# A change to a kernel

A Trainium2 kernel in Tile. Each change is traced through the code before it is run; then its result is given, and at the end why.

## The inputs

From the reference program:

~~~python
D_MODEL = 1024
BATCH = 1
SEQ = 128
DEPTH = 1
DEC_BATCH = 1
DEC_SEQ = 512
PAST_LEN = 128
GRID_W = 64
HEAD_DIM = 64
H_A = 8
H_B = 8
KV_B = 2
G_B = H_B // KV_B
W_A = H_A * HEAD_DIM
W_B = H_B * HEAD_DIM
KV_W_B = KV_B * HEAD_DIM
MIX_WIDTH = W_A + W_B
IN_WIDTH = 3 * W_A + W_B + 2 * KV_W_B
NA_ROWS = 8
NA_COLS = 16
SWA_WINDOW = 128
BLOCK = 128
D_FF = 2816
ROPE_THETA = 10000.0
EPS = 1e-6
NEG_INF = -1e30
kernel_name = 'hybrid_natten_swa_diffusion_step'
_first_inputs = setup_inputs
_narrow_inputs = setup_inputs
~~~

The reference program's inputs, by name, type and shape:

~~~text
x_prompt: float32 [1, 128, 1024]
x_sample: float32 [1, 512, 1024]
cache_a_k: float32 [1, 1, 128, 8, 64]
cache_a_v: float32 [1, 1, 128, 8, 64]
cache_b_k: float32 [1, 1, 128, 2, 64]
cache_b_v: float32 [1, 1, 128, 2, 64]
c: float32 [1, 1024]
c_ctx: float32 [1024]
w_mod: float32 [1, 1024, 6144]
b_mod: float32 [1, 6144]
g_mix_pre: float32 [1, 1024]
g_mix_post: float32 [1, 1024]
g_ffn_pre: float32 [1, 1024]
g_ffn_post: float32 [1, 1024]
w_in: float32 [1, 1024, 2304]
rpb_a: float32 [1, 8, 15, 31]
sink_b: float32 [1, 2, 4]
g_grp_a: float32 [1, 512]
g_grp_b: float32 [1, 512]
w_out: float32 [1, 1024, 1024]
w_up: float32 [1, 1024, 5632]
conv_w: float32 [1, 3, 5632]
conv_b: float32 [1, 5632]
w_down: float32 [1, 2816, 1024]
~~~

## The kernel

This version passes the check below. Parts that the changes do not touch are left out, as marked.

~~~python
from contextlib import ExitStack
import concourse.bass as bass
import concourse.tile as tile
from concourse import mybir
from concourse._compat import with_exitstack
from concourse.masks import make_identity
F32 = mybir.dt.float32
F32R = mybir.dt.float32r
ACTF = mybir.ActivationFunctionType
ALU = mybir.AluOpType
AX = mybir.AxisListType
D = 1024
KD = 8
T = 640
# ... lines 15 to 17 left out
EPS = 1e-6
NEG = -8e30
NU = 10
@with_exitstack
def trunk_kernel(
# ... lines 23 to 25 left out
    w_mod, b_mod, g_mix_pre, g_mix_post, g_ffn_pre, g_ffn_post, w_in, rpb_a, sink_b,
# ... lines 27 to 29 left out
):
# ... lines 31 to 45 left out
    wout = w_out[0]
    wup = w_up[0]
    wdn = w_down[0]
    cp_ = ctx.enter_context(tc.tile_pool(name="const", bufs=1))
    up_ = ctx.enter_context(tc.tile_pool(name="u", bufs=NU))
    ws_ = ctx.enter_context(tc.tile_pool(name="ws", bufs=2))
    wr_ = ctx.enter_context(tc.tile_pool(name="wr", bufs=2))
    pp_ = ctx.enter_context(tc.tile_pool(name="p", bufs=4))
# ... lines 54 to 61 stand in the diff
    pst = ctx.enter_context(tc.tile_pool(name="pst", bufs=2, space=bass.MemoryType.PSUM))
    pso = ctx.enter_context(tc.tile_pool(name="pso", bufs=2, space=bass.MemoryType.PSUM))
    def const(shape, name, dt=F32):
        return cp_.tile(shape, dt, tag=name, name=name)
    def U(shape, name, dt=F32):
        return up_.tile(shape, dt, tag="u", name=name)
    def WS(shape, name):
        return ws_.tile(shape, F32, tag="ws", name=name)
    def PB(shape, name, dt=F32):
# ... lines 71 to 76 stand in the diff
        return pt_.tile(shape, dt, tag="pt", name=name)
    def SM(shape, name):
        return sm_.tile(shape, F32, tag="sm", name=name)
    PSB = {"g": psg, "s": pss, "t": pst, "o": pso}
    def PS(kind, name):
        return PSB[kind].tile([128, 512], F32, tag=kind, name=name)
    def f(ap):
        return ap.bitcast(F32)
    def act(out, in_, func=ACTF.Copy, **kw):
        return nc.scalar.activation(out=out, in_=in_, func=func, **kw)
    def tt(out, a, b, op, eng=None):
        return (eng or nc.vector).tensor_tensor(out=out, in0=a, in1=b, op=op)
    def ts(out, a, s1, s2, op0, op1=None, eng=None):
        e = eng or nc.vector
        if op1 is None:
            return e.tensor_scalar(out=out, in0=a, scalar1=s1, scalar2=None, op0=op0)
        return e.tensor_scalar(out=out, in0=a, scalar1=s1, scalar2=s2, op0=op0, op1=op1)
    def stt(out, a, s, b, op0, op1):
        return nc.vector.scalar_tensor_tensor(out=out, in0=a, scalar=s, in1=b, op0=op0, op1=op1)
    def split(hi, lo, src):
        act(hi, src)
        tt(lo, src, f(hi), ALU.subtract)
    def mm(out, l, r, start, stop, **kw):
        return nc.tensor.matmul(out, l, r, start=start, stop=stop, skip_group_check=True, **kw)
    def mm3(out, lh, ll, rh, rl, start, stop):
        mm(out, lh, rh, start, False)
        mm(out, lh, rl, False, False)
        mm(out, ll, rh, False, stop)
    ident = const([128, 128], "ident")
    sel = const([128, 2], "sel")
    T1 = const([128, 88], "T1")
    T2 = const([128, 176], "T2")
    cpad = const([128, KD, 32], "cpad")
    G1 = const([128, KD, 2], "G1")
    S1 = const([128, KD, 2], "S1")
    G2 = const([128, KD, 2], "G2")
    S2 = const([128, KD, 2], "S2")
    ones = const([128, 2], "ones")
    nhalf = const([128, 1], "nhalf")
    sink = const([128, 8], "sink")
# ... lines 117 to 122 stand in the diff
        ts(v, ss, 1.0 / n, EPS, ALU.mult, ALU.add, eng=nc.gpsimd)
        r = SM([128, 1], name + "r")
        tt(r, v, nhalf, ALU.pow, eng=nc.gpsimd)
        return r
# ... lines 127 to 137 stand in the diff
            nc.sync.dma_start(out=xt[t][jj * 64:jj * 64 + 64, :], in_=xsj[2 * t + jj])
    nc.sync.dma_start(out=xt[4], in_=xp)
    for src, o, n in (
        (b_mod[0].rearrange("(a b) -> a b", b=128), W_MODT, 48),
        (g_mix_pre[0].rearrange("(a b) -> a b", b=128), W_GM, 8),
        (g_ffn_pre[0].rearrange("(a b) -> a b", b=128), W_GF, 8),
        (g_grp_a[0].rearrange("(a b) -> a b", b=128), W_GA, 4),
    ):
        nc.scalar.dma_start(out=rows1[o:o + n, :], in_=src)
    for kv in range(2):
        nc.scalar.dma_start(
            out=rows1[W_GB:W_GB + 4, kv * 64:kv * 64 + 64],
            in_=g_grp_b[0].rearrange("(kv g d) -> kv g d", kv=2, g=4)[kv],
# ... lines 151 to 154 left out
    def load_wm(st):
        for i, o in enumerate((0, D)):
            t = U([128, KD, 256], f"wm{st}_{i}")
            nc.sync.dma_start(
                out=t, in_=wmod[:, o + st * 256:o + st * 256 + 256].rearrange("(k p) f -> p k f", p=128))
            wm[st, i] = t
    def load_vw(st):
        w = WS([128, 2, 512], "vw")
# ... lines 163 to 204 stand in the diff
    for t_, o in ((0, W_CC), (1, W_C)):
        act(cpad[:, :, t_], T1[:, o:o + 8], ACTF.Silu)
    xnT = [U([128, 4, T], f"xnT{i}") for i in range(2)]
    for t in range(5):
        junk = wr_.tile([128, D], F32R, tag="wh", name="junk")
        ss = SM([128, 1], "ssx")
        act(junk, xt[t], ACTF.Square, accum_out=ss)
        r = rstd(ss, D, "rx")
        ts(xt[t], xt[t], r, None, ALU.mult)
    for k in range(KD):
        ps = PS("t", "pxs")
        for t in range(4):
            nc.tensor.transpose(ps[:, t * 128:t * 128 + 128], xt[t][:, k * 128:k * 128 + 128], ident)
# ... lines 218 to 221 left out
        if k % 4 == 3:
            kb = k // 4
            ps = PS("t", "pxp")
            for i in range(4):
                kk = kb * 4 + i
                nc.tensor.transpose(ps[:, i * 128:i * 128 + 128], xt[4][:, kk * 128:kk * 128 + 128], ident)
# ... lines 228 to 240 left out
        ps_ = PS(kind, "pscol")
# ... lines 242 to 260 left out
    for st in range(4):
# ... lines 262 to 266 left out
        kb = st // 2
# ... lines 268 to 270 left out
        for k in (2 * st, 2 * st + 1):
            kk = k % 4
            hf = QT([128, T], "hf")
            ts(hf[:, 0:512], xnT[kb][:, kk, 0:512], G1[:, k, 1:2], S1[:, k, 1:2], ALU.mult, ALU.add)
            ts(hf[:, 512:640], xnT[kb][:, kk, 512:640], G1[:, k, 0:1], S1[:, k, 0:1], ALU.mult, ALU.add)
            split(hH[kb][:, kk, :], hL[kb][:, kk, :], hf)
        k2 = slice(2 * st, 2 * st + 2)
        kk2 = slice(2 * st - 4 * kb, 2 * st - 4 * kb + 2)
# ... lines 279 to 283 left out
        split(wh, wl, vw[st])
        if st == 0:
            pv_ = [PS(kd, "psv") for kd in ("g", "g", "o", "s", "t")]
        for k in (2 * st, 2 * st + 1):
            for t, sl in ((0, slice(512, 640)), (2, slice(64, 192)), (3, slice(192, 320)), (4, slice(320, 448)), (1, None)):
                l_ = (hxH[:, k, :], hxL[:, k, :]) if t == 1 else (hh(k, 0, sl), hh(k, 1, sl))
                mm3(pv_[t], l_[0], l_[1], wh[:, k % 2, :], wl[:, k % 2, :], k == 0, k == KD - 1)
    Vt = [U([128, 5, 4, 2, 64], f"V{i}", F32R) for i in range(2)]
    for t in range(5):
        for i in range(2):
            src = pv_[t][:, i * 256:i * 256 + 256].rearrange("p (h d) -> p h d", d=64)
            split(Vt[i][:, t, :, 0, :], Vt[i][:, t, :, 1, :], src)
        if t == 0:
            vo = FP([128, 512], "vo")
# ... lines 298 to 322 stand in the diff
            nc.sync.dma_start(out=dst, in_=src)
        wh = wr_.tile([128, KD, 128], F32R, tag="wh", name="wh")
        wl = wr_.tile([128, KD, 128], F32R, tag="wl", name="wl")
        split(wh, wl, w)
        return wh, wl
    def wcol(src, f0):
        return lambda w: [(w, src[:, f0:f0 + 128].rearrange("(k p) f -> p k f", p=128))]
    def wcol_qb(g):
        return lambda w: [
            (w[:, :, kv * 64:kv * 64 + 64],
             win[:, 1536 + kv * 256 + g * 64:1536 + kv * 256 + g * 64 + 64].rearrange("(k p) f -> p k f", p=128))
            for kv in range(2)
        ]
    def tgemm(w, ch):
        wh, wl = w
        ps_ = PS("g", "psg")
        s_ = slice(ch * 320, ch * 320 + 320)
        for k in range(KD):
            mm3(ps_[:, 0:320], wh[:, k, :], wl[:, k, :], hh(k, 0, s_), hh(k, 1, s_), k == 0, k == KD - 1)
            yield 0.41
        return ps_
    RW = [slice(0, 64), slice(64, 128)]
    def put_q(q, do, src, view=lambda x: x):
        n = src.shape[-1] if len(src.shape) == 2 else None
        for e in range(2):
            own, oth = RW[e], RW[1 - e]
            act(view(q[own, e, :])[:, do] if n is None else q[own, e, do:do + n], src[own])
# ... lines 350 to 356 left out
    def put_k(kt, do, src, view=lambda x: x):
# ... lines 358 to 364 left out
    def scores(ps_, q, e, qs, kt, ks, W, po=0):
        own = RW[e]
        mm(ps_[:, po:po + W], q[:, e, qs], kt[:, e, ks:ks + W], True, False)
        mm(ps_[:, po:po + W], q[own, 2, qs], kt[own, e, ks:ks + W], False, True)
    def k_ctx(kt, src, step, cnt):
        for e in range(2):
            def dst(rows):
# ... lines 372 to 376 left out
    def prompt_k_out(kp, pt, dst):
        nc.tensor.transpose(pt[:, 128:256], kp, ident)
        ko = FP([128, 128], "ko")
# ... lines 380 to 382 left out
    def qk_gen(p):
# ... lines 384 to 388 left out
        ps_ = yield from tgemm(w, 0)
        put_q(q, 0, ps_[:, 0:320])
        w2 = wtile(wcol(win, 512 + p * 128))
        ps_ = yield from tgemm(w, 1)
        put_q(q, 320, ps_[:, 0:320])
        ku = U([128, 2576], f"k{p}", F32R)
        kt = ku[:, 0:2304].rearrange("p (e c) -> p e c", e=2)
        vc = ku[:, 2304:2560].rearrange("p (h s d) -> p h s d", h=2, s=2)
        split(vc[:, :, 0, :], vc[:, :, 1, :], cc[:, 1].rearrange("p (h d) -> p h d", h=2))
        ps_ = yield from tgemm(w2, 0)
        put_k(kt, 128, ps_[:, 0:320])
        put_k(kt, 576, ps_[:, 192:320])
        ps_ = yield from tgemm(w2, 1)
        put_k(kt, 704, ps_[:, 0:192])
        put_k(kt, 1024, ps_[:, 192:320])
        nc.vector.tensor_copy(cc[:, 2], ps_[:, 192:320])
        pt = PS("g", "pst")
        nc.tensor.transpose(pt[:, 0:128], cc[:, 0], ident)
        k_ctx(kt, pt[:, 0:128], 448, 3)
        prompt_k_out(cc[:, 2], pt, nak[:, p * 128:p * 128 + 128])
        QK[p] = (q, kt, vc)
        yield 0.22
    def soft1(ps_, W, tab, init):
        pb = PB([128, 512], "P")
        nm = SM([128, 1], "nm")
        nc.vector.tensor_tensor_reduce(
            out=pb[:, 0:W], in0=ps_[:, 0:W], in1=tab, scale=-0.125, scalar=init,
            op0=ALU.add, op1=ALU.min, accum_out=nm)
# ... lines 417 to 519 stand in the diff
            scores(ps_, q, e, slice(512, 640), kt, ko, 128)
            hv.append(ps_)
        yield
        mx = SM([128, 2], "mx")
        for e in range(2):
            nc.vector.tensor_reduce(out=mx[:, e:e + 1], in_=hv[e][:, 0:128], axis=AX.X, op=ALU.max)
        nm = SM([128, 2], "nm2")
        ts(nm, mx, -0.125, None, ALU.mult)
        if sk is not None:
            tt(nm, nm, nsink[:, sk:sk + 5:4], ALU.min)
        pb = PB([128, 512], "P")
        sm = SM([128, 2], "sm2")
        for e in range(2):
            act(pb[:, e * 128:e * 128 + 128], hv[e][:, 0:128], ACTF.Exp, scale=0.125,
                bias=nm[:, e:e + 1], accum_out=sm[:, e:e + 1])
        if sk is not None:
            es = SM([128, 2], "es2")
            tt(es, nm, sink[:, sk:sk + 5:4], ALU.add)
            act(es, es, ACTF.Exp)
            tt(sm, sm, es, ALU.add)
        yield
        rc = SM([128, 2], "rc2")
        nc.vector.reciprocal(out=rc, in_=sm)
        for e in range(2):
            ts(pb[:, e * 128:e * 128 + 128], pb[:, e * 128:e * 128 + 128], rc[:, e:e + 1], None, ALU.mult)
        yield
        pst_ = PS("t", "psT")
# ... lines 547 to 580 stand in the diff
            w = WS([128, 2, 512], "wms")
            nc.sync.dma_start(
                out=w, in_=wmod[i * 256:i * 256 + 256, fb * 512:fb * 512 + 512].rearrange("(k p) f -> p k f", p=128))
            for j in range(2):
                k = 2 * i + j
                g = k % 4
                nc.tensor.matmul(
                    ps_[32 * g:32 * g + 32, :], cpad[:, k, :], w[:, j, :],
                    start=(k < 4), stop=(k >= 4), tile_position=(0, 32 * g), skip_group_check=True,
                )
            yield 0.9
        m = ada_sb(ps_)
        if out is not None:
            out.append(m)
# ... lines 595 to 600 left out
        yield 0.5
    fill = []
    def fill_run(us, last=None):
        while fill and us > 0:
            try:
                us -= next(fill[0][1])
            except StopIteration:
# ... lines 608 to 616 stand in the diff
            pj, pf = self.prev if self.prev else (None, None)
            if pj:
# ... lines 619 to 636 stand in the diff
    def run_jobs(jobs, us, at=None):
        for n, (job, fin) in enumerate(jobs):
            if at is not None and n == 3:
                at()
            pipe.slot(job, fin, us)
    cs = kvU = kbt = vb1 = vb2 = None
    def vbt(t, kv):
        return (vb1 if t < 3 else vb2)[:, t % 3, kv, :]
    def put_vb(t, src):
        d = (vb1 if t < 3 else vb2)[:, t % 3, :, :].rearrange("p h (s d) -> p h s d", s=2)
        split(d[:, :, 0, :], d[:, :, 1, :], src.rearrange("p (h d) -> p h d", h=2))
    def rope(pss_, put):
        mask = [i ^ 16 for i in range(32)]
        for src, o, n in ((pss_[0][:, 0:320], 0, 320), (pss_[1][:, 0:192], 320, 192)):
            rx = FP([128, 2, 320], "rx")
            x_, sh = rx[:, 0, 0:n], rx[:, 1, 0:n]
            tt(x_, src, cs[:, 0, o:o + n], ALU.mult)
            nc.vector.stream_shuffle(sh, src, mask)
            tt(sh, sh, cs[:, 1, o:o + n], ALU.mult)
            tt(x_, x_, sh, ALU.add)
            put(slice(o // 64, (o + n) // 64), x_.rearrange("p (j r c) -> p j r c", r=8, c=8))
    def sview(c0):
        return lambda t: t[:, c0:c0 + 512].rearrange("p (r j c) -> p j r c", j=8, r=8)
    def kb_gen():
        nonlocal cs, kvU, kbt, vb1, vb2
        cs = PT([128, 2, 512], "cs")
        nc.sync.dma_start(out=cs, in_=rope_cs.rearrange("a p t -> p a t"))
        kvU = U([128, 2576], "kvU", F32R)
        kbt = kvU[:, 0:1792].rearrange("p (e c) -> p e c", e=2)
# ... lines 666 to 668 left out
        p0 = yield from tgemm(w, 0)
        p1 = yield from tgemm(w, 1)
# ... lines 671 to 678 left out
        pt = PS("g", "pstb")
# ... lines 680 to 684 left out
    def vb_gen():
        w = wtile(wcol(win, 2176))
        vbT = FP([128, T], "vbT")
        p0 = yield from tgemm(w, 0)
        vv = jview(vbT[:, 0:512])
        act(vv[:, 0:5], p0[:, 0:320].rearrange("p (j r c) -> p j r c", j=5, r=8))
        p1 = yield from tgemm(w, 1)
        act(vv[:, 5:8], p1[:, 0:192].rearrange("p (j r c) -> p j r c", j=3, r=8))
        act(vbT[:, 512:640], p1[:, 192:320])
        pt = PS("g", "pstb")
        for t in range(4):
            nc.tensor.transpose(pt[:, t * 128:t * 128 + 128], vbT[:, t * 128:t * 128 + 128], ident)
        for t in range(4):
            put_vb(1 + t, pt[:, t * 128:t * 128 + 128])
        pt = PS("g", "pstb")
        nc.tensor.transpose(pt[:, 0:128], vbT[:, 512:640], ident)
        put_vb(0, pt[:, 0:128])
        vbo = FP([128, 128], "vbo")
        nc.vector.tensor_copy(vbo, pt[:, 0:128])
        nc.scalar.dma_start(out=nbv, in_=vbo)
        yield 0.5
    QB = {}
    def qb_gen(g):
        q = QT([128, 3, T], f"qb{g}", F32R)
        w = wtile(wcol_qb(g))
        p0 = yield from tgemm(w, 0)
        p1 = yield from tgemm(w, 1)
        put_q(q, 512, p1[:, 192:320])
        rope((p0, p1), lambda js, x_: put_q(q, js, x_, sview(0)))
# ... lines 714 to 770 stand in the diff
        if kv == 0:
            return alloc_pt(kv)
# ... lines 773 to 779 stand in the diff
        if p == 0:
            oaH = U([128, 4, T], "oaH", F32R)
            oaL = U([128, 4, T], "oaL", F32R)
        if p < 3:
            fill.append((f"qk{p + 1}", qk_gen(p + 1)))
            us = 13.4 / 9
        else:
            fill.append(("kb", kb_gen()))
# ... lines 788 to 799 stand in the diff
        L = U([128, 4, 512], name + "L", F32R)
        for i in range(2):
            w = WS([128, 2, 512], "wo")
            fs = slice(half * 512, half * 512 + 512)
            if grp == 0:
                nc.sync.dma_start(
                    out=w, in_=wout[i * 256:i * 256 + 256, fs].rearrange("(k p) f -> p k f", p=128))
            else:
                for kv in range(2):
                    r0 = 512 + kv * 256 + i * 128
                    nc.sync.dma_start(
                        out=w[kv * 64:kv * 64 + 64], in_=wout[r0:r0 + 128, fs].rearrange("(k p) f -> p k f", p=64))
            for j in range(2):
                kk = 2 * i + j
                gcol = T1[:, (W_GB if grp else W_GA) + kk:(W_GB if grp else W_GA) + kk + 1]
                act(H[:, kk, :], w[:, j, :], scale=gcol)
                stt(L[:, kk, :], w[:, j, :], gcol, f(H[:, kk, :]), ALU.mult, ALU.subtract)
        return H, L
    def wa_gen(half):
        H, L = load_wo(0, half, f"wa{half}")
        for t in range(5):
            if half == 0:
                Y.append(PT([128, D], f"Y{t}"))
            ps_ = PS("g", "psya")
            sl = slice(t * 128, t * 128 + 128)
            for k in range(4):
                mm3(ps_, oaH[:, k, sl], oaL[:, k, sl], H[:, k, :], L[:, k, :], k == 0, k == 3)
                yield 0.65
            act(Y[t][:, half * 512:half * 512 + 512], ps_, scale=rA[:, t:t + 1])
    wm1 = PT([128, 512], "wm1")
    nc.scalar.dma_start(out=wm1, in_=wmask_c[:, 0:512])
    wm2 = PT([128, 640], "wm2")
    nc.scalar.dma_start(out=wm2, in_=wmask_c[:, 512:1152])
    KB = [(0, 384), (0, 512), (256, 512), (384, 384)]
# ... lines 834 to 843 stand in the diff
        if g < 3:
            fill.append((f"qb{g + 1}", qb_gen(g + 1)))
            fill.append((f"ada{6 + g}", ada_gen(6 + g)))
            us = 10.5 / 9
        else:
            fill.append(("ada9", ada_gen(9)))
            fill.append(("wa0", wa_gen(0)))
# ... lines 851 to 857 stand in the diff
    pipe.slot(None, None, 2.0)
# ... lines 859 to 865 stand in the diff
        nc.sync.dma_start(out=sb, in_=sel_c[:, 2:258])
        for i in range(2):
            ms = []
            for _ in ada_gen(fb0 + i, ms):
                pass
            bg = WS([128, 2, 512], "bg")
            nc.sync.dma_start(
                out=bg[:, 0], in_=b_mod[0, (fb0 + i) * 512:(fb0 + i) * 512 + 512].unsqueeze(0).to_broadcast([128, 512]))
            nc.sync.dma_start(out=bg[:, 1], in_=gpost[0, i * 512:i * 512 + 512].unsqueeze(0).to_broadcast([128, 512]))
            for t_ in range(2):
                ps_ = PS("s", "psgt")
                nc.tensor.matmul(ps_, sb[:, 128 * t_:128 + 128 * t_], ms[0], start=True, stop=True)
                o_ = gg[t_][:, i * 512:i * 512 + 512]
                tt(o_, ps_, bg[:, 0], ALU.add)
                tt(o_, o_, bg[:, 1], ALU.mult)
# ... lines 881 to 889 left out
    for t in range(5):
        sl = slice(t * 128, t * 128 + 128)
        ss2 = SM([128, 2], "ssy")
        for half in range(2):
            H, L = wb[half]
# ... lines 895 to 903 left out
        ss = SM([128, 1], "ssyt")
# ... lines 905 to 914 left out
        for kb in range(2):
            pt = PS("t", "psh2")
# ... lines 917 to 920 left out
            for kk in range(4):
                k = kb * 4 + kk
                ks = slice(kk * 128, kk * 128 + 128)
# ... lines 924 to 939 left out
    for fi in range(NF):
# ... lines 941 to 945 left out
        for gv in range(2):
# ... lines 947 to 950 left out
            for ch in range(2):
# ... lines 952 to 956 left out
                o_ = cvt[:, c0:c0 + n - 2]
# ... lines 958 to 969 left out
    for half in range(2):
# ... lines 971 to 973 left out
        def down(t, wk, f0, j):
            aH, aL = ah[f0 // 4]
# ... lines 976 to 978 left out
        def fin(t):
            if half == 0:
                nc.vector.tensor_copy(y0[t], pd[t])
                jk = PB([128, 512], "jk2")
                act(jk, pd[t], ACTF.Square, accum_out=ssd[0][t])
                return
            jk = PB([128, 512], "jk2")
            act(jk, pd[t], ACTF.Square, accum_out=ssd[1][t])
            ss = SM([128, 1], "ssdt")
            tt(ss, ssd[0][t], ssd[1][t], ALU.add, eng=nc.gpsimd)
            r = rstd(ss, D, "rd")
            g_ = gg2[0 if t == 0 else 1]
            stt(y0[t], y0[t], r, g_[:, 0:512], ALU.mult, ALU.mult)
            tt(Y[t][:, 0:512], y0[t], Y[t][:, 0:512], ALU.add)
            yb = PB([128, 512], "yb")
            stt(yb, pd[t], r, g_[:, 512:1024], ALU.mult, ALU.mult)
            tt(Y[t][:, 512:1024], yb, Y[t][:, 512:1024], ALU.add)
            nc.sync.dma_start(out=(yp if t == 0 else ys[(t - 1) * 128:t * 128, :]), in_=Y[t])
# ... lines 997 to 1018 left out
def _consts():
# ... lines 1020 to 1037 left out
    L = np.where(k >= q, 0.0, NEG).astype(np.float32)
    H = np.where(k <= q, 0.0, NEG).astype(np.float32)
# ... lines 1040 to 1053 left out
def kernel(**inputs):
# ... lines 1055 to 1062 left out
    for name in _INS + _CONST:
        a = _np.ascontiguousarray(consts[name] if name in consts else inputs[name])
        arrays[f"in_{name}_dram"] = a
        args.append(nc.dram_tensor(f"in_{name}_dram", a.shape, _mybir.dt.from_np(a.dtype), kind="ExternalInput").ap())
    for i, (shape, dtype) in enumerate(_OUTS):
        dt = _mybir.dt.from_np(_np.dtype(dtype))
        args.append(nc.dram_tensor(f"out_{i}_dram", shape, dt, kind="ExternalOutput").ap())
# ... lines 1070 to 1073 left out
~~~

## The check

Each version is built for the chip and then run in the instruction-level simulator with its race detector on. The run must end, and the outputs must be finite and agree with the reference within bounds. A version can fail by a data race, a semaphore race, a deadlock, NaN or inf, wrong values, a read of memory that it has not written, or a refusal by the build. The simulator fills memory that was never written with NaN and refuses most reads of bytes that still belong to an earlier tile. Tile gives a tile its slot at its first write; tiles of one tag take their slots in the order in which the code first writes them, while other ready work may be reordered; a deadlock over slots is found when the kernel is built.

## Change 1, to the kernel above

~~~diff
--- before.py
+++ after.py
@@ -54,8 +54,8 @@
     fp_ = ctx.enter_context(tc.tile_pool(name="fp", bufs=2))
     qp_ = ctx.enter_context(tc.tile_pool(name="q", bufs=2))
     pt_ = ctx.enter_context(tc.tile_pool(name="pt", bufs=12))
-    sm_ = ctx.enter_context(tc.tile_pool(name="sm", bufs=40))
-    sq_ = ctx.enter_context(tc.tile_pool(name="sq", bufs=1))
+    sm_ = ctx.enter_context(tc.tile_pool(name="sm", bufs=24))
+    tr_ = ctx.enter_context(tc.tile_pool(name="tr", bufs=2))
     dr_ = ctx.enter_context(tc.tile_pool(name="dr", bufs=1, space=bass.MemoryType.DRAM))
     psg = ctx.enter_context(tc.tile_pool(name="psg", bufs=2, space=bass.MemoryType.PSUM))
     pss = ctx.enter_context(tc.tile_pool(name="pss", bufs=2, space=bass.MemoryType.PSUM))
@@ -71,6 +71,8 @@
         return pp_.tile(shape, dt, tag="p", name=name)
     def FP(shape, name, dt=F32):
         return fp_.tile(shape, dt, tag="fp", name=name)
+    def TR(shape, name):
+        return tr_.tile(shape, F32, tag="tr", name=name)
     def QT(shape, name, dt=F32):
         return qp_.tile(shape, dt, tag="q", name=name)
     def PT(shape, name, dt=F32):
@@ -117,6 +119,8 @@
     nsink = const([128, 8], "nsink")
     rA = const([128, 5], "rA")
     rB = const([128, 5], "rB")
+    ssA = const([128, 5], "ssA")
+    ssB = const([128, 5], "ssB")
     W_MODT, W_C, W_CC, W_GM, W_GF, W_GA, W_GB = 0, 48, 56, 64, 72, 80, 84
     def rstd(ss, n, name):
         v = SM([128, 1], name + "v")
@@ -127,11 +131,28 @@
     make_identity(nc, ident)
     nc.vector.memset(ones, 1.0)
     nc.vector.memset(nhalf, -0.5)
+    nc.vector.memset(ssA, 0.0)
+    nc.vector.memset(ssB, 0.0)
     nc.vector.memset(cpad, 0.0)
     rows1 = FP([128, 128], "rows1")
     nc.scalar.dma_start(out=rows1[W_CC:W_CC + 8, :], in_=c_ctx.rearrange("(a b) -> a b", b=128))
     nc.scalar.dma_start(out=rows1[W_C:W_C + 8, :], in_=c[0].rearrange("(a b) -> a b", b=128))
+    rp_ = QT([8, 1920], "rp")
+    rp = rp_[:, 0:465].rearrange("p (a w) -> p a w", a=15)
+    nc.scalar.dma_start(out=rp, in_=rpb_a[0])
+    nc.scalar.dma_start(
+        out=sink, in_=sink_b[0].rearrange("a b -> (a b)").unsqueeze(0).to_broadcast([128, 8]))
     xt = [PT([128, D], f"xs{t}") for t in range(5)]
+    PW = 48
+    rpx = rp_[:, 465:465 + 1440].rearrange("p (v a w) -> p v a w", v=2, a=15)
+    nc.gpsimd.memset(rp_[:, 465:465 + 1440], NEG)
+    def rev(ap, o, n):
+        return bass.AP(tensor=ap.tensor, offset=ap.offset + 14 * 31 + o, ap=[list(ap.ap[0]), [-31, 15], [1, n]])
+    ts(rpx[:, 0, :, 15:31], rev(rp, 7, 16), 8.0, None, ALU.mult)
+    ts(rpx[:, 1, :, 8:39], rev(rp, 0, 31), 8.0, None, ALU.mult)
+    ts(nsink, sink, -1.0, None, ALU.mult, eng=nc.gpsimd)
+    scr = dr_.tile([2, 16, 120, PW], F32, name="scr")
+    ftab = dr_.tile([2, 16, 120 * 32], F32, name="ftab")
     xsj = xs.rearrange("(r j c) d -> j r c d", r=8, j=8, c=8)
     for t in range(4):
         for jj in range(2):
@@ -163,42 +184,40 @@
         nc.sync.dma_start(
             out=w, in_=win[st * 256:st * 256 + 256, 1024:1536].rearrange("(k p) f -> p k f", p=128))
         vw[st] = w
-    for fn, st in ((load_wm, 0), (load_vw, 0), (load_wm, 1), (load_vw, 1), (load_wm, 2), (load_wm, 3), (load_vw, 2), (load_vw, 3)):
-        fn(st)
-    PW = 48
-    rp_ = PT([120, 128], "rp")
-    rp = rp_[:, 0:32]
-    nc.gpsimd.dma_start(out=rp[:, 0:31], in_=rpb_a[0].rearrange("h r c -> (h r) c"))
-    rpx = rp_[:, 32:128].rearrange("p (v w) -> p v w", v=2)
-    nc.gpsimd.memset(rpx, NEG)
-    ts(rpx[:, 0, 15:31], rp[:, 7:23], 8.0, None, ALU.mult, eng=nc.gpsimd)
-    ts(rpx[:, 1, 8:39], rp[:, 0:31], 8.0, None, ALU.mult, eng=nc.gpsimd)
-    scr = dr_.tile([2, 16, 120, PW], F32, name="scr")
-    ftab = dr_.tile([2, 16, 120 * 32], F32, name="ftab")
-    for v in range(2):
-        nc.gpsimd.dma_start(
-            out=scr[v].rearrange("q a w -> a q w"),
-            in_=rpx[:, v, :].unsqueeze(1).to_broadcast([120, 16, PW]),
-        )
-    for v in range(2):
-        sv = scr[v, 0]
-        nc.gpsimd.dma_start(
-            out=ftab[v].rearrange("q (a k) -> q a k", k=32),
-            in_=bass.AP(tensor=sv.tensor, offset=sv.offset + 15, ap=[[120 * PW - 1, 16], [PW, 120], [1, 32]]),
-        )
-    traw = [[PT([128, 4, 256], f"traw{v}{i}") for i in range(2)] for v in range(2)]
-    for i in range(2):
+    def load_scr():
         for v in range(2):
-            for r in range(8):
-                for jj in range(2):
-                    (nc.gpsimd if v else nc.sync).dma_start(
-                        out=traw[v][i][jj * 64 + r * 8:jj * 64 + r * 8 + 8, :, :],
-                        in_=ftab[v].rearrange("q (h x) -> q h x", h=8)[
-                            jj * 8:jj * 8 + 8, i * 4:i * 4 + 4, (7 - r) * 32:(7 - r) * 32 + 256],
-                    )
-    nc.gpsimd.dma_start(
-        out=sink, in_=sink_b[0].rearrange("a b -> (a b)").unsqueeze(0).to_broadcast([128, 8]))
-    ts(nsink, sink, -1.0, None, ALU.mult, eng=nc.gpsimd)
+            nc.sync.dma_start(
+                out=scr[v].rearrange("q (h a) w -> h q (a w)", h=8),
+                in_=rp_[:, 465 + 720 * v:1185 + 720 * v].unsqueeze(1).to_broadcast([8, 16, 720]),
+            )
+    def load_ftab():
+        for v in range(2):
+            sv = scr[v, 0]
+            nc.sync.dma_start(
+                out=ftab[v].rearrange("q (a k) -> q a k", k=32),
+                in_=bass.AP(tensor=sv.tensor, offset=sv.offset + 15, ap=[[120 * PW - 1, 16], [PW, 120], [1, 32]]),
+            )
+    traw = {}
+    def load_traw(h):
+        traw[h] = t = TR([128, 2, 256], f"traw{h}")
+        for v in range(2):
+            for jj in range(2):
+                fv = ftab[v]
+                nc.sync.dma_start(
+                    out=t[jj * 64:jj * 64 + 64, v, :],
+                    in_=bass.AP(tensor=fv.tensor, offset=fv.offset + jj * 8 * 3840 + h * 480,
+                                ap=[[32, 8], [3840, 8], [1, 256]]))
+    load_scr()
+    for st in range(2):
+        load_wm(st)
+        load_vw(st)
+    load_ftab()
+    load_wm(2)
+    load_wm(3)
+    load_traw(0)
+    load_traw(1)
+    load_vw(2)
+    load_vw(3)
     ps = PS("s", "psr1")
     nc.tensor.transpose(ps[:, 0:88], rows1[0:88, :], ident[0:88, 0:88])
     nc.vector.tensor_copy(T1, ps[:, 0:88])
@@ -298,25 +317,29 @@
             nc.vector.tensor_copy(vo, pv_[0])
             nc.scalar.dma_start(out=nav, in_=vo)
     tabs = {}
-    def make_tab(h):
+    def tab_ops(h, perm_engs):
         tb = tabs[h] = PT([128, 896], f"tab{h}")
+        tr = traw[h]
         g = nc.gpsimd
-        def perm(dst, v, j0, nj, p0, p1):
-            g.tensor_copy(
-                dst.rearrange("p (j r c) -> p j r c", r=8, c=8),
-                traw[v][h // 4][p0:p1, h % 4, :].rearrange("p (r j c) -> p j r c", r=8, j=4)[:, j0:j0 + nj],
-            )
-        g.memset(tb[0:64, 832:896], NEG)
-        g.memset(tb[64:128, 0:64], NEG)
-        g.memset(tb[:, 192:320], 0.0)
-        g.memset(tb[:, 576:704], 0.0)
-        perm(tb[:, 320:576], 0, 0, 4, 0, 128)
-        perm(tb[0:64, 0:192], 0, 0, 3, 0, 64)
-        perm(tb[64:128, 64:192], 1, 1, 2, 64, 128)
-        perm(tb[0:64, 704:832], 1, 1, 2, 0, 64)
-        perm(tb[64:128, 704:896], 0, 1, 3, 64, 128)
-    for h in range(4):
-        make_tab(h)
+        def perm(n, o, v, j0, nj, p0, p1):
+            b_ = tr[p0:p1, v, :]
+            src = bass.AP(tensor=b_.tensor, offset=b_.offset + 7 * 32 + j0 * 8,
+                          ap=[list(b_.ap[0]), [8, nj], [-32, 8], [1, 8]])
+            dst = tb[p0:p1, o:o + nj * 64].rearrange("p (j r c) -> p j r c", r=8, c=8)
+            e = perm_engs[n % len(perm_engs)]
+            return lambda: act(dst, src) if e is nc.scalar else e.tensor_copy(dst, src)
+        return [
+            perm(0, 320, 0, 0, 4, 0, 128),
+            lambda: (g.memset(tb[0:64, 832:896], NEG), g.memset(tb[64:128, 0:64], NEG)),
+            perm(1, 0, 0, 0, 3, 0, 64),
+            lambda: (g.memset(tb[:, 192:320], 0.0), g.memset(tb[:, 576:704], 0.0)),
+            perm(2, 64, 1, 1, 2, 64, 128),
+            perm(3, 704, 1, 1, 2, 0, 64),
+            perm(4, 704, 0, 1, 3, 64, 128),
+        ]
+    for h in range(2):
+        for fn in tab_ops(h, (nc.scalar, nc.vector)):
+            fn()
     def wtile(srcs, scale=None):
         w = WS([128, KD, 128], "wst")
         for dst, src in srcs(w):
@@ -417,103 +440,105 @@
         sm = SM([128, 1], "smx")
         act(pb[:, 0:W], pb[:, 0:W], ACTF.Exp, scale=-1.0, bias=nm, accum_out=sm)
         return pb, nm, sm
-    def soft2(pb, nm, sm, W, es):
+    def soft2(pb, nm, sm, W, es, e):
         if es is not None:
             tt(sm, sm, es, ALU.add)
         rc = SM([128, 1], "rc")
         nc.vector.reciprocal(out=rc, in_=sm)
-        ts(pb[:, 0:W], pb[:, 0:W], rc, None, ALU.mult)
+        if e:
+            act(pb[:, 0:W], pb[:, 0:W], scale=rc)
+        else:
+            ts(pb[:, 0:W], pb[:, 0:W], rc, None, ALU.mult)
     def sink_exp(nm, hd):
         es = SM([128, 1], "es")
         act(es, sink[:, hd:hd + 1], ACTF.Exp, bias=nm)
         return es
-    def pv_mm(ob, seq):
-        n = len(seq)
-        o_, v, (ph, pl) = seq[0]
-        mm(o_, v, ph, True, n == 1 and False)
-        for o2, v2, (ph2, pl2) in seq[1:]:
-            mm(o2, v2, ph2, False, False)
-            mm(o2, v2, pl2, False, False)
-        mm(o_, v, pl, False, True)
-    def o_sum(ob, e, N):
-        o = PB([128, 512], "o32")
-        act(o[0:64, 0:N], ob[64:128, 0:N])
-        tt(o[RW[e], 0:N], ob[0:64, 0:N], o[0:64, 0:N], ALU.add)
-        return o
-    def o_put(o, e, N, dH, dL, view, sq, first, sview):
-        s = RW[e]
-        act(dH, view(o[s, 0:N]))
-        tt(dL, view(o[s, 0:N]), f(dH), ALU.subtract)
-        if first:
-            act(sq, view(o[s, 0:N]), ACTF.Square)
+    def pv_mm(ob, seqs):
+        def one(n, vs, ps_, start, stop):
+            for e in range(2):
+                c_, v, ph, pl = seqs[e][n]
+                mm(ob[64 * e:64 * e + 64, c_], v[:, 64 * vs:64 * vs + 64], pl if ps_ else ph, start, stop)
+        N = len(seqs[0])
+        one(0, 0, 0, True, False)
+        for n in range(1, N):
+            for vs, ps_ in ((0, 0), (0, 1), (1, 0)):
+                one(n, vs, ps_, False, False)
+        one(0, 0, 1, False, False)
+        one(0, 1, 0, False, True)
+    def o_put(ob, N, dH, dL, view, t0, ss):
+        act(dH, view(ob[:, 0:N]))
+        sqt = PB([128, 512], "sqt")
+        if N == 128:
+            act(sqt[:, 0:N], ob[:, 0:N], ACTF.Square)
         else:
-            act(o[s, 0:N], o[s, 0:N], ACTF.Square)
-            tt(sview(sq), sview(sq), view(o[s, 0:N]), ALU.add, eng=nc.gpsimd)
+            act(view2(sqt) if view is jsrc else sqt, view(ob[:, 0:N]), ACTF.Square)
+        tt(dL, view(ob[:, 0:N]), f(dH), ALU.subtract)
+        yield
+        ps_ = PS("o", "psst")
+        nt = N // 128
+        for t in range(nt):
+            nc.tensor.matmul(ps_[:, 2 * t:2 * t + 2], sqt[:, t * 128:t * 128 + 128], ones, start=True, stop=True)
+        tt(ss[:, t0:t0 + nt], ss[:, t0:t0 + nt], ps_[:, 0:2 * nt:2], ALU.add)
+        yield
     KS = [(0, 320), (192, 384), (448, 384), (704, 320)]
     TS_ = [(576, 320), (320, 384), (192, 384), (0, 320)]
     TP = [(64, 192, 0), (0, 128, 256), (128, 256, 0), (0, 128, 192)]
     oaH = oaL = None
     jview = lambda t: t.rearrange("p (r j c) -> p j r c", j=8, r=8)
     jsrc = lambda t: t.rearrange("p (j r c) -> p j r c", j=8, r=8)
-    def natten_jobs(p, sq):
+    view2 = jview
+    def natten_jobs(p):
         q, kt, vc = QK[p]
-        for e in range(2):
+        pts = [None, None]
+        def tile_job(i, e):
             h = 2 * p + e
-            pt_of = {}
-            def alloc(h=h):
-                pt_of["l"] = (PT([128, 8, 128], "ptH", F32R), PT([128, 8, 128], "ptL", F32R))
-                pt_of["c"] = PT([128, 2, 512], "ptC", F32R)
-            def tile_job(i, e=e, h=h, pt_of=pt_of, alloc=alloc):
-                ks, W = KS[i]
-                t0 = TS_[i][0]
-                ps_ = PS("s", "psS")
-                scores(ps_, q, e, slice(128 * i, 128 * i + 128), kt, ks, W)
-                yield
-                pb, nm, sm = soft1(ps_, W, tabs[h][:, t0:t0 + W], 3e38)
-                yield
-                soft2(pb, nm, sm, W, None)
-                yield
-                pst_ = PS("t", "psT")
-                for n, o in enumerate(TP[i]):
-                    nc.tensor.transpose(pst_[:, n * 128:n * 128 + 128], pb[:, o:o + 128], ident)
-                yield
-                if i == 0:
-                    alloc()
-                lH, lL = pt_of["l"]
-                cX = pt_of["c"]
-                split(lH[:, 2 * i:2 * i + 2, :], lL[:, 2 * i:2 * i + 2, :],
-                      pst_[:, 0:256].rearrange("p (n q) -> p n q", n=2))
-                if i in (0, 3):
-                    z = slice(0, 64) if i == 0 else slice(64, 128)
-                    for l_ in (lH, lL):
-                        nc.gpsimd.memset(f(l_[z, (0 if i == 0 else 7), :]), 0.0)
-                split(cX[:, 0, i * 128:i * 128 + 128], cX[:, 1, i * 128:i * 128 + 128], pst_[:, 256:384])
-                yield
-            def fin(e=e, h=h, pt_of=pt_of):
-                lH, lL = pt_of["l"]
-                cX = pt_of["c"]
-                ob = PS("o", "psO")
+            ks, W = KS[i]
+            t0 = TS_[i][0]
+            ps_ = PS("s", "psS")
+            scores(ps_, q, e, slice(128 * i, 128 * i + 128), kt, ks, W)
+            yield
+            pb, nm, sm = soft1(ps_, W, tabs[h][:, t0:t0 + W], 3e38)
+            yield
+            soft2(pb, nm, sm, W, None, e)
+            yield
+            pst_ = PS("t", "psT")
+            for n, o in enumerate(TP[i]):
+                nc.tensor.transpose(pst_[:, n * 128:n * 128 + 128], pb[:, o:o + 128], ident)
+            yield
+            if i == 0:
+                pts[e] = (PT([128, 8, 128], "ptH", F32R), PT([128, 8, 128], "ptL", F32R), PT([128, 2, 512], "ptC", F32R))
+            lH, lL, cX = pts[e]
+            split(lH[:, 2 * i:2 * i + 2, :], lL[:, 2 * i:2 * i + 2, :],
+                  pst_[:, 0:256].rearrange("p (n q) -> p n q", n=2))
+            if i in (0, 3):
+                z = slice(0, 64) if i == 0 else slice(64, 128)
+                for l_ in (lH, lL):
+                    nc.gpsimd.memset(f(l_[z, (0 if i == 0 else 7), :]), 0.0)
+            split(cX[:, 0, i * 128:i * 128 + 128], cX[:, 1, i * 128:i * 128 + 128], pst_[:, 256:384])
+            yield
+        def fin():
+            ob = PS("o", "psO")
+            seqs = []
+            for e in range(2):
+                h = 2 * p + e
+                lH, lL, cX = pts[e]
                 V = lambda t: Vt[h // 4][:, t, h % 4, :, :].rearrange("p s d -> p (s d)")
-                L = lambda a, b: (lH[:, a:b, :], lL[:, a:b, :])
-                pv_mm(ob, [
-                    (ob, vc[:, e, :, :].rearrange("p s d -> p (s d)"), (cX[:, 0], cX[:, 1])),
-                    (ob[:, 0:256], V(2), L(1, 3)),
-                    (ob[:, 128:384], V(3), L(3, 5)),
-                    (ob[:, 256:512], V(4), L(5, 7)),
-                    (ob[:, 0:128], V(1), L(0, 1)),
-                    (ob[:, 384:512], V(1), L(7, 8)),
+                L = lambda a: (lH[:, a:a + 2, :], lL[:, a:a + 2, :])
+                seqs.append([
+                    (slice(0, 512), vc[:, e, :, :].rearrange("p s d -> p (s d)"), cX[:, 0], cX[:, 1]),
+                    (slice(0, 256), V(2), *L(1)),
+                    (slice(128, 384), V(3), *L(3)),
+                    (slice(256, 512), V(4), *L(5)),
+                    (slice(0, 128), V(1), lH[:, 0, :], lL[:, 0, :]),
+                    (slice(384, 512), V(1), lH[:, 7, :], lL[:, 7, :]),
                 ])
-                yield
-                o = o_sum(ob, e, 512)
-                s = RW[e]
-                o_put(o, e, 512, jview(oaH[s, p, 128:640]), jview(oaL[s, p, 128:640]), jsrc,
-                      jview(sq[s, 128:640]) if p == 0 else sq[s, 128:640], p == 0, jview)
-                if h + 4 < 8:
-                    make_tab(h + 4)
-                yield
-            for i in range(4):
-                yield tile_job(i), (fin if i == 3 else None)
-    def prompt_job(q, kt, ko, V, dH, dL, sq, first, sk):
+            pv_mm(ob, seqs)
+            yield
+            yield from o_put(ob, 512, jview(oaH[:, p, 128:640]), jview(oaL[:, p, 128:640]), jsrc, 1, ssA)
+        for i in range(4):
+            for e in range(2):
+                yield tile_job(i, e), (fin if (i, e) == (3, 1) else None)
+    def prompt_job(q, kt, ko, V, dH, dL, ss, sk):
         hv = []
         for e in range(2):
             ps_ = PS("s", "psS")
@@ -547,34 +572,18 @@
         for e in range(2):
             nc.tensor.transpose(pst_[:, e * 128:e * 128 + 128], pb[:, e * 128:e * 128 + 128], ident)
         yield
-        t = PT([128, 2, 512], "pt", F32R)
-        split(t[:, 0, 0:256], t[:, 1, 0:256], pst_[:, 0:256])
+        t = PB([128, 2, 256], "pt", F32R)
+        split(t[:, 0, :], t[:, 1, :], pst_[:, 0:256])
         yield
         ob = PS("o", "psO")
-        for e in range(2):
-            cs_ = slice(e * 128, e * 128 + 128)
-            mm(ob[:, cs_], V(e), t[:, 0, cs_], True, False)
-            mm(ob[:, cs_], V(e), t[:, 1, cs_], False, True)
-        o = PB([128, 512], "o32")
-        act(o[0:64, 0:256], ob[64:128, 0:256])
-        for e in range(2):
-            s = RW[e]
-            tt(o[s, 256:384], ob[0:64, e * 128:e * 128 + 128], o[0:64, e * 128:e * 128 + 128], ALU.add)
-        act(dH, o[:, 256:384])
-        tt(dL, o[:, 256:384], f(dH), ALU.subtract)
-        if first:
-            act(sq, o[:, 256:384], ACTF.Square)
-        else:
-            act(o[:, 384:512], o[:, 256:384], ACTF.Square)
-            tt(sq, sq, o[:, 384:512], ALU.add, eng=nc.gpsimd)
+        pv_mm(ob, [[(slice(0, 128), V(e), t[:, 0, e * 128:e * 128 + 128], t[:, 1, e * 128:e * 128 + 128])]
+                   for e in range(2)])
         yield
-    def stat(sq, dst):
-        for t in range(5):
-            ps_ = PS("g", "psst")
-            nc.tensor.matmul(ps_[:, 0:2], sq[:, t * 128:t * 128 + 128], ones, start=True, stop=True)
-            v = SM([128, 1], "stv")
-            ts(v, ps_[:, 0:1], 1.0 / 512, EPS, ALU.mult, ALU.add)
-            tt(dst[:, t:t + 1], v, nhalf, ALU.pow, eng=nc.gpsimd)
+        yield from o_put(ob, 128, dH, dL, lambda x: x, 0, ss)
+    def stat(ss, dst):
+        v = SM([128, 5], "stv")
+        ts(v, ss, 1.0 / 512, EPS, ALU.mult, ALU.add, eng=nc.gpsimd)
+        tt(dst, v, nhalf.to_broadcast([128, 5]), ALU.pow, eng=nc.gpsimd)
     def ada_gen(fb, out=None):
         ps_ = PS("g", "psada")
         for i in range(4):
@@ -608,9 +617,14 @@
                 name = fill.pop(0)[0]
                 if last is not None and name == last:
                     return
+    bg = []
     class Pipe:
         prev = None
         fins = []
+        def fin_step(self):
+            for g_ in list(self.fins):
+                if next(g_, 1) == 1:
+                    self.fins.remove(g_)
         def slot(self, job, fin, us):
             if job is not None:
                 next(job)
@@ -619,18 +633,18 @@
                 next(pj)
             if job is not None:
                 next(job)
-            for g_ in self.fins:
-                for _ in g_:
-                    pass
-            self.fins = []
+            self.fin_step()
             fill_run(us / 2)
             if pj:
                 next(pj)
                 next(pj)
-                if pf:
-                    g_ = pf() if callable(pf) else pf
-                    next(g_)
-                    self.fins.append(g_)
+            self.fin_step()
+            if pj and pf:
+                g_ = pf() if callable(pf) else pf
+                next(g_)
+                self.fins.append(g_)
+            if bg:
+                bg.pop(0)()
             fill_run(us / 2)
             self.prev = (job, fin) if job is not None else None
     pipe = Pipe()
@@ -714,57 +728,56 @@
         QB[g] = q
     def window_jobs(g, alloc):
         q = QB[g]
-        for kv in range(2):
+        pts = [None, None]
+        def tile_job(t, kv):
             hd = kv * 4 + g
-            st = {}
-            def tile_job(t, kv=kv, hd=hd, st=st):
-                ks, W = KB[t]
-                nch = W // 128
-                ps_ = PS("s", "psS")
-                scores(ps_, q, kv, slice(128 * t, 128 * t + 128), kbt, ks, W)
-                yield
-                pb, nm, sm = soft1(ps_, W, MB[t], nsink[:, hd:hd + 1])
-                es = sink_exp(nm, hd)
-                yield
-                soft2(pb, nm, sm, W, es)
-                yield
-                pst_ = PS("t", "psT")
-                for n in range(nch):
-                    nc.tensor.transpose(pst_[:, n * 128:n * 128 + 128], pb[:, n * 128:n * 128 + 128], ident)
-                yield
-                if t == 0:
-                    st["p"] = alloc(kv)
-                aH, aL, bH, bL = st["p"]
-                pc = pst_.rearrange("p (n q) -> p n q", q=128)
-                a0, a1, asl, b0, b1, bsl = (
-                    (1, 3, slice(0, 3, 2), 0, 1, slice(2, 3)),
-                    (1, 4, slice(1, 6, 2), 0, 1, slice(3, 4)),
-                    (0, 2, slice(4, 7, 2), 2, 4, slice(0, 5, 4)),
-                    (0, 1, slice(7, 8), 1, 3, slice(1, 6, 4)),
-                )[t]
-                split(aH[:, asl, :], aL[:, asl, :], pc[:, a0:a1, :])
-                split(bH[:, bsl, :], bL[:, bsl, :], pc[:, b0:b1, :])
-                yield
-            def fin(kv=kv, st=st):
-                aH, aL, bH, bL = st["p"]
-                ob = PS("o", "psO")
+            ks, W = KB[t]
+            nch = W // 128
+            ps_ = PS("s", "psS")
+            scores(ps_, q, kv, slice(128 * t, 128 * t + 128), kbt, ks, W)
+            yield
+            pb, nm, sm = soft1(ps_, W, MB[t], nsink[:, hd:hd + 1])
+            es = sink_exp(nm, hd)
+            yield
+            soft2(pb, nm, sm, W, es, kv)
+            yield
+            pst_ = PS("t", "psT")
+            for n in range(nch):
+                nc.tensor.transpose(pst_[:, n * 128:n * 128 + 128], pb[:, n * 128:n * 128 + 128], ident)
+            yield
+            if t == 0:
+                pts[kv] = alloc(kv)
+            aH, aL, bH, bL = pts[kv]
+            pc = pst_.rearrange("p (n q) -> p n q", q=128)
+            a0, a1, asl, b0, b1, bsl = (
+                (1, 3, slice(0, 3, 2), 0, 1, slice(2, 3)),
+                (1, 4, slice(1, 6, 2), 0, 1, slice(3, 4)),
+                (0, 2, slice(4, 7, 2), 2, 4, slice(0, 5, 4)),
+                (0, 1, slice(7, 8), 1, 3, slice(1, 6, 4)),
+            )[t]
+            split(aH[:, asl, :], aL[:, asl, :], pc[:, a0:a1, :])
+            split(bH[:, bsl, :], bL[:, bsl, :], pc[:, b0:b1, :])
+            yield
+        def fin():
+            ob = PS("o", "psO")
+            seqs = []
+            for kv in range(2):
+                aH, aL, bH, bL = pts[kv]
                 A = lambda a, b: (aH[:, a:b, :], aL[:, a:b, :])
                 B = lambda a, b: (bH[:, a:b, :], bL[:, a:b, :])
-                pv_mm(ob, [
-                    (ob, vbt(5, kv), B(2, 6)),
-                    (ob[:, 0:256], vbt(1, kv), A(0, 2)),
-                    (ob[:, 0:384], vbt(2, kv), A(2, 5)),
-                    (ob[:, 128:512], vbt(3, kv), A(5, 8)),
-                    (ob[:, 256:512], vbt(4, kv), B(0, 2)),
+                seqs.append([
+                    (slice(0, 512), vbt(5, kv), *B(2, 6)),
+                    (slice(0, 256), vbt(1, kv), *A(0, 2)),
+                    (slice(0, 384), vbt(2, kv), *A(2, 5)),
+                    (slice(128, 512), vbt(3, kv), *A(5, 8)),
+                    (slice(256, 512), vbt(4, kv), *B(0, 2)),
                 ])
-                yield
-                o = o_sum(ob, kv, 512)
-                s = RW[kv]
-                o_put(o, kv, 512, obH[s, g, 128:640], obL[s, g, 128:640], lambda x: x,
-                      sqs[1][s, 128:640], g == 0, lambda x: x)
-                yield
-            for t in range(4):
-                yield tile_job(t), (fin if t == 3 else None)
+            pv_mm(ob, seqs)
+            yield
+            yield from o_put(ob, 512, obH[:, g, 128:640], obL[:, g, 128:640], lambda x: x, 1, ssB)
+        for t in range(4):
+            for kv in range(2):
+                yield tile_job(t, kv), (fin if (t, kv) == (3, 1) else None)
     def alloc_pt(kv):
         return [PT([128, 8 if i < 2 else 6, 128], f"pw{i}", F32R) for i in range(4)]
     def alloc_u(kv):
@@ -773,7 +786,6 @@
         a = U([128, 2, 8, 128], "pwa", F32R)
         b = U([128, 2, 6, 128], "pwb", F32R)
         return [a[:, 0], a[:, 1], b[:, 0], b[:, 1]]
-    sqa = sq_.tile([128, T], F32, tag="sq", name="sqa")
     fill.append(("qk0", qk_gen(0)))
     fill_run(1e9, "qk0")
     for p in range(4):
@@ -788,12 +800,18 @@
             fill.append(("vb", vb_gen()))
             fill.append(("qb0", qb_gen(0)))
             us = 20.0 / 9
-        run_jobs(natten_jobs(p, sqa), us)
+        if p < 3:
+            for h in (2 * p + 2, 2 * p + 3):
+                load_traw(h)
+                bg.extend(tab_ops(h, (nc.gpsimd,)))
+        run_jobs(natten_jobs(p), us)
         q, kt, vc = QK[p]
         pj = prompt_job(
             q, kt, 1024, lambda e, p=p: Vt[p // 2][:, 0, (2 * p + e) % 4, :, :].rearrange("p s d -> p (s d)"),
-            oaH[:, p, 0:128], oaL[:, p, 0:128], sqa[:, 0:128], p == 0, None)
+            oaH[:, p, 0:128], oaL[:, p, 0:128], ssA, None)
         run_jobs([(pj, pj)], us)
+        while bg:
+            bg.pop(0)()
         fill_run(1e9, f"qk{p + 1}" if p < 3 else "qb0")
     def load_wo(grp, half, name):
         H = U([128, 4, 512], name + "H", F32R)
@@ -834,10 +852,8 @@
     MB = [wm1[:, 128:512], wm2[:, 0:512], wm2[:, 128:640], wm1[:, 0:384]]
     obH = U([128, 4, T], "obH", F32R)
     obL = U([128, 4, T], "obL", F32R)
-    sqs = [sqa]
     def group_a_done():
-        stat(sqa, rA)
-        sqs.append(sq_.tile([128, T], F32, tag="sq", name="sqb"))
+        stat(ssA, rA)
     m1 = []
     Y = []
     for g in range(4):
@@ -851,7 +867,7 @@
             us = 17.0 / 9
         run_jobs(window_jobs(g, alloc_pt if g < 3 else alloc_u), us, group_a_done if g == 0 else None)
         pj = prompt_job(
-            QB[g], kbt, 768, lambda kv: vbt(0, kv), obH[:, g, 0:128], obL[:, g, 0:128], sqs[1][:, 0:128], g == 0, g)
+            QB[g], kbt, 768, lambda kv: vbt(0, kv), obH[:, g, 0:128], obL[:, g, 0:128], ssB, g)
         run_jobs([(pj, pj)], us)
         if g < 3:
             fill_run(1e9, f"ada{6 + g}")
@@ -859,7 +875,7 @@
     pipe.slot(None, None, 1.0)
     fill.append(("wa1", wa_gen(1)))
     fill_run(1e9, "wa1")
-    stat(sqs[1], rB)
+    stat(ssB, rB)
     def ada_gate(fb0, gpost, name):
         gg = [QT([128, D], f"{name}{t_}") for t_ in range(2)]
         sb = FP([128, 256], "selb")
~~~

### Trace

1. Hunks in order.
 - Pools: `sm` goes from 40 to 24 slots, `sq` is removed, `tr` (2 slots) is added, with helper `TR`.
 - Constants `ssA`, `ssB` [128,5] are added and zeroed. `rp_` becomes a `q` tile [8,1920] with reversed reads. The sink load moves to the scalar queue.
 - `load_scr`, `load_ftab` and `load_traw` replace the old loads, on the sync queue, in a new order.
 - `tab_ops` replaces `make_tab`: heads 0 and 1 up front, the rest through `bg`.
 - `soft2` gains `e`. `pv_mm` writes each head to its own 64 PSUM partitions. `o_put` adds a ones-matmul into `ss` through tag `o`.
 - Natten, window and prompt jobs interleave the two heads. The prompt tile moves from `pt` to `p`. `stat` shrinks.
 - `Pipe` gets `fin_step` and `bg`; the driver is adapted.

2. Bias source. `rp = rp_[:, 0:465]` is 15×31 per head. `rpx` starts at 465 with 2·15·48 = 1440 columns, ending at 1905, inside 1920. All 1440 columns are memset to NEG before the two `ts` writes, so the padding is defined. `rev(rp, 7, 16)` starts at row 14 and steps −31, so row a holds old row 14−a, columns 7..22 as before. The last row starts at 0+o, inside the data. The slot is 1920·4 = 7680 bytes, equal to the `q` tile `[128, 3, T]`.

3. DRAM path. `scr[v]` viewed `h q (a w)` is [8,16,720]; the source slice is 720 wide, broadcast 16 times: shapes agree. The `ftab` read touches scr[q, a, 15+k−q], columns 0 to 46 of 48. `load_traw` reads offset jj·30720 + h·480 + r·32 + q·3840, 256 elements; for h=7, r=7 the in-row end is 3360+224+255 = 3839, the last element. Its out is [64,256] against an in of [8,8,256]; `xt[t][jj*64:...]` from `xsj[...]`, a [8,8,1024] source into [64,1024], has the same form in the passing kernel, so the builder accepts it. Scr to ftab to traw is ordered by Tile's tracking of the DRAM tiles.

4. Does the reversed table give the old values? The old source at partition row r, index m was row 7−r+m. New index n at row r is reversed row r+n, that is 14−r−n. `perm` reads from 7·32 with step −32, so n = 7−m, giving 7−r+m. Equal. The five (o, v, j0, nj, p0, p1) tuples match the five old calls one by one, and the four memsets remain. Every column has a writer in both partition halves: 0:64 is written for the low half by perm and for the high half by memset, and 832:896 the other way round.

5. TR slots. traw 0 and 1 fill two slots. `tab_ops` for 0 and 1 run before the job loop, so they come before `load_traw(2)` in program order. For p=0, 14 closures enter `bg`; nine slots pop nine and `while bg` drains five before the next `load_traw(4)`. Heads 2 and 3 are complete before p=1 reads `tabs[2]`. No circular wait.

6. `pv_mm`. For n=0 the two starts write ob[0:64, 0:512] and ob[64:128, 0:512]. Could the second start clear the first's bits? The Trainium skill's PSUM page puts the zero region at bank × written quadrants: 0–1 for e=0, 2–3 for e=1, so disjoint. Later terms accumulate on set bits, including windows 0:128 and 384:512. Products are hi·hi, hi·lo and lo·hi; only lo·lo is dropped, negligible beside the other splits. `v[:, 64:128]` is the low part in both `vc`/`Vt` (s before d) and `vbt`.

7. Is a float32r matmul at PSUM partition 64 legal? `mm` passes no `tile_position`, while the F32 `ada_gen` matmul gives `(0, 32 * g)`. `scores` uses `q[own, 2, qs]` with rows 64:128 and no position, so row placement is inferred already; the output start determines the column tile. The same PSUM page says float32r matmuls force col_grp=0xf, yet measured clearing followed the written quadrants. Whether the builder refuses a float32r column tile is not stated, so this remains the largest open doubt.

8. `o_put`. Head e now sits on rows 64e, the rows `RW[e]` used before. `dL` has one PSUM input. `view2(sqt)` stores squares in the token order of `oaH`. Four [128,2] outputs in one bank each use start=True and nothing accumulates after, so cleared bits do no harm. The strided read `ps_[:, 0:2*nt:2]` has nt columns, matching `ss[:, t0:t0+nt]`. Four pairs of 128 features sum to 512, as `stat` divides.

9. Generator counts. A tile job yields five times: two nexts in its own slot, three as previous. Prompt has five before `pv_mm`, then the fin's `next` runs `pv_mm`, and two `fin_step` calls do the rest. Natten p=3 finishes in window slot 0, its prompt in slot 1, and `group_a_done` runs before n=3: `ssA` is complete. At the end the slot with 2.0 issues the last prompt `pv_mm`, and the slot with 1.0 runs both halves: `ssB` is complete before `stat(ssB, rB)`. `next(g_, 1) == 1` is false for a yielded None.

10. Slots. Tag `o` order is ob1, psst1, ob2, psst2: ob1's readers precede ob2, so two banks do. Tag `p`: prompt pb, next pb, sqt and prompt t make four of four, each with readers earlier than the next claimant. Tag `pt`: natten has 6 probability tiles, 2 current tabs and 2 next, 10 of 12; window has wm1, wm2, cs, vb2 and 8, which is 12; g=3 has wm1, wm2, vb2, 4 and five Y, 12.

11. `sm` at 24. In the down stage the visible standing set is `ss`, `v`, `r`: three. Some SM users are in left-out lines, so the total is not fully visible.

12. Space. `sq` frees 2560 bytes and sixteen `sm` slots at 32 bytes free 512; `tr` adds 4096 and the two constants 64. Net growth is about 1.1 KiB; the overall total cannot be formed.

13. Operands. `act(..., scale=rc)` follows `act(H..., scale=gcol)`. GpSimd in `stat` and `tab_ops` touches only SBUF. The local `bg` in `ada_gate` does not rebind the list that `slot` uses.

14. Forecast. Values, slot orders and generator counts close. The riskiest access is the float32r write at partitions 64:128, closed for accumulation by the per-quadrant zero region but open for builder rules; space comes second. Passing is the likelier result, with a build refusal as the main alternative.

Verdict before the run: it passes the check (chance of passing: 69 in 100).

### Result

The version was refused by the build.

~~~text
ValueError: Not enough space for pool "tr" with 4 kb per partition, max_allocated=0 in MemoryType.SB. There was 3.34375 kb per partition left
  Pool allocated at kernel.py:58
  line 1087, in kernel: trunk_kernel(tc, *args)
~~~

## Trying a fix

The message says that pool `tr` asks for 4 KiB per partition and 3.34375 KiB, or 3424 bytes, is left. `TR([128, 2, 256], f"traw{h}")` is 2·256·4 = 2048 bytes, and the added line `bufs=2` makes 4096, so 672 bytes are missing. Step 12 counted the growth but could not form the total. A repair must free 672 bytes. Shrinking `sm` cannot: all its 24 slots hold 768 bytes. One `tr` slot would make `load_traw(1)` wait for table reads written later. The tile itself has waste: both v=1 `perm` calls have j0=1, nj=2, so they read only columns 8 to 23 of each 32-wide row. Storing those 16 columns makes a tile of 384 elements, 1536 bytes, and the pool 3072.

~~~diff
--- before.py
+++ after.py
@@ -195,17 +195,19 @@
             sv = scr[v, 0]
             nc.sync.dma_start(
-                out=ftab[v].rearrange("q (a k) -> q a k", k=32),
-                in_=bass.AP(tensor=sv.tensor, offset=sv.offset + 15, ap=[[120 * PW - 1, 16], [PW, 120], [1, 32]]),
+                out=ftab[v][:, 0:120 * (32 - 16 * v)].rearrange("q (a k) -> q a k", k=32 - 16 * v),
+                in_=bass.AP(tensor=sv.tensor, offset=sv.offset + 15 + 8 * v,
+                            ap=[[120 * PW - 1, 16], [PW, 120], [1, 32 - 16 * v]]),
             )
     traw = {}
     def load_traw(h):
-        traw[h] = t = TR([128, 2, 256], f"traw{h}")
+        traw[h] = t = TR([128, 384], f"traw{h}")
         for v in range(2):
+            kw = 32 - 16 * v
             for jj in range(2):
                 fv = ftab[v]
                 nc.sync.dma_start(
-                    out=t[jj * 64:jj * 64 + 64, v, :],
-                    in_=bass.AP(tensor=fv.tensor, offset=fv.offset + jj * 8 * 3840 + h * 480,
-                                ap=[[32, 8], [3840, 8], [1, 256]]))
+                    out=t[jj * 64:jj * 64 + 64, 256 * v:256 * v + 8 * kw],
+                    in_=bass.AP(tensor=fv.tensor, offset=fv.offset + jj * 8 * 3840 + h * 15 * kw,
+                                ap=[[kw, 8], [3840, 8], [1, 8 * kw]]))
     load_scr()
     for st in range(2):
@@ -323,7 +325,8 @@
         g = nc.gpsimd
         def perm(n, o, v, j0, nj, p0, p1):
-            b_ = tr[p0:p1, v, :]
-            src = bass.AP(tensor=b_.tensor, offset=b_.offset + 7 * 32 + j0 * 8,
-                          ap=[list(b_.ap[0]), [8, nj], [-32, 8], [1, 8]])
+            kw = 32 - 16 * v
+            b_ = tr[p0:p1, 256 * v:256 * v + 8 * kw]
+            src = bass.AP(tensor=b_.tensor, offset=b_.offset + 7 * kw + (j0 - v) * 8,
+                          ap=[list(b_.ap[0]), [8, nj], [-kw, 8], [1, 8]])
             dst = tb[p0:p1, o:o + nj * 64].rearrange("p (j r c) -> p j r c", r=8, c=8)
             e = perm_engs[n % len(perm_engs)]
~~~

Pool `tr` falls to 3072 bytes, 352 below what is left, and no SBUF pool is printed after it. For v=1 the row pitch becomes 16 in `ftab`, in the load and in `perm`, with the 8-column shift moved into the `scr` read; v=0 is unchanged. Every DMA keeps its three dimensions. The refusal hid everything later: the float32r matmuls at partition 64, slot waits and values are still untested, which is the main risk. Chance of passing: 66 in 100.

The patched version was refused by the build.

~~~text
DOES NOT COMPILE: (Matmult: I-1186)Source Kernel "kernel:"File "kernel.py",line 102 [INTERNAL_ERROR] [NCC_IXCG864] ISA check failed
 6# 0x0000559D8458A59B in bin/walrus_driver
[cut]
~~~

### A second try, on top of the first

The first fault is gone: the message no longer names pool `tr`, and another fault that it hid now shows. The build refuses a `Matmult` from line 102, which counts out to the `nc.tensor.matmul` line in `mm`, with an ISA check failure; the text is cut and names no operand. The new form through `mm` is in `pv_mm`: float32r stationary slices of 64 columns into `ob[64 * e:64 * e + 64, c_]`. Before, `pv_mm` used all 128 columns from partition 0. The Trainium skill's PSUM page says float32r matmuls force col_grp=0xf, so a 64-column tile likely cannot be encoded; step 7 left this open. The repair must keep each head on its own 64 partitions. `ada_gen` already builds F32 column tiles with `tile_position`, so reading both operands as F32 supplies that without new tiles.

~~~diff
--- before.py
+++ after.py
@@ -461,5 +461,6 @@
             for e in range(2):
                 c_, v, ph, pl = seqs[e][n]
-                mm(ob[64 * e:64 * e + 64, c_], v[:, 64 * vs:64 * vs + 64], pl if ps_ else ph, start, stop)
+                mm(ob[64 * e:64 * e + 64, c_], f(v[:, 64 * vs:64 * vs + 64]), f(pl if ps_ else ph), start, stop,
+                   tile_position=(0, 64 * e))
         N = len(seqs[0])
         one(0, 0, 0, True, False)
~~~

`f` only relabels the bits, so the hi and lo parts keep their values, and the three products still sum in F32. Column tiles at 0 and 64 follow the F32 form of `ada_gen`, and every other float32r matmul writes 128 partitions from 0. Slots and space do not change. The risks are that a 64-wide tile differs from the 32-wide ones that passed, that a bitcast view of a rearranged slice is refused, or that a later fault was hidden. Chance of passing: 77 in 100.

The patched version passed the check.

The runs confirm that pool `tr` now fits and that the patched version passes; it was not run on a chip. The patches together cure both refusals and add no order. The first try's reason for ruling out `sm` needs a supplement: freeing 672 of its 768 bytes would leave three slots, and whether these are enough is not shown. It gives up float32r operands in `pv_mm`, whose products now read F32. The last edit changed two things at once, `f(...)` and `tile_position`, so neither is proven alone. Slot counts and the two-head layout stay.

## Why change 1 failed

Two faults stood in the version, each refused in the build.

The first is the rule that a pool must fit in what remains of SBUF per partition; the Trainium skill's SBUF page gives the base, about 208 KiB usable. Removing `sq` (2560 bytes) and sixteen `sm` slots (512) frees 3072 bytes, while `tr`, `ssA` and `ssB` add 4160. Net growth is 1088. Before the change no `tr` pool existed, and about 416 bytes were spare, provided that nothing left out alters a pool.

The second concerns the column tile. The message names only the line in `mm`, but the last patch changes nothing except the matmuls of `pv_mm`, so the refused one is among them. They were float32r matmuls with 64-column outputs at partition 64 × e, and the same products as F32 with `tile_position=(0, 64 * e)` passed. Whether both values of e were refused is not shown. The forced col_grp=0xf that the second try cites means all four column groups, which a column tile that starts at partition 64 contradicts; that this is the exact check that failed is likely, not shown. The old `pv_mm` kept clear of it: hi and lo halves filled all 128 columns, and `o_sum` added them.

On a chip. The build refuses this version, so no program exists and nothing reaches a chip.

The trace in hindsight. Step 12 went wrong: "Net growth is about 1.1 KiB; the overall total cannot be formed." The growth is right. The second half was assumed, and step 14 then ranked space second to the step 7 doubt.

The printed shapes give a lower bound in bytes: `u` 10 × 10304 = 103040, `ws` 8192, `wr` (`wh`, `wl`) 16384, `p` 8192, `fp` 5120, `q` 15360, `pt` 12 × 4096 = 49152, `sm` 768, and the printed constants 3136 with 32-byte padding. That is 209344. Out of about 212,800 at most about 3,500 remains, already below the 4096 that `tr` needs. The message's 3424 is lower, a difference that the printed shapes do not explain. Dropping the padding still leaves less than 4096.

Step 7 named the right doubt but left it open. Its comparison with `scores` covers rows of the array only: those float32r matmuls still write 128 partitions from 0. No float32r matmul printed in the passing kernel had a narrower output, while the F32 one in `ada_gen` did. Once `tr` fitted, the build refused a `Matmult` issued through `mm`, and the patched version passed after the `pv_mm` operands became F32 with an explicit position.

To carry over. When a change trades one SBUF pool for another, sum every pool, for each tag the largest printed tile times the slots, and compare even that lower bound with the usable space of about 208 KiB. A growth of about 1 KiB decides the build when the kernel is nearly full. When a matmul gains a column tile, look for a passing one of the same dtype and output width; an F32 example does not vouch for float32r.
